# A change to a kernel

A Trainium2 kernel in raw Bass. Each change is traced through the code before it is run; then its result is given, and at the end why.

## The inputs

From the reference program:

~~~python
D_MODEL = 1024
BATCH = 1
SEQ = 512
DEPTH = 2
DEC_BATCH = 8
DEC_SEQ = 1
PAST_LEN = 1024
PAGE_SIZE = 128
N_MIXERS = 2
N_NSA_LAYERS = (DEPTH + 1) // 2
N_SSM_LAYERS = DEPTH // 2
N_HEADS = 16
HEAD_DIM = 64
N_KV_HEADS = 4
GROUP = N_HEADS // N_KV_HEADS
CMP_BLOCK = 32
CMP_STRIDE = 16
CMP_RATIO = CMP_BLOCK // CMP_STRIDE
SEL_BLOCK = 64
TOP_N = 16
WINDOW = 512
Q_CHUNK = 64
ROPE_THETA = 10000.0
Q_W = N_HEADS * HEAD_DIM
KV_W = N_KV_HEADS * HEAD_DIM
IN_W = Q_W + 6 * KV_W + 3 * N_HEADS
SSM_GROUP = 16
SSM_GROUPS = D_MODEL // SSM_GROUP
SSM_STATE = 64
D_FF = 4 * D_MODEL
EPS = 1e-6
NEG = -1e30
FORCE = 1e9
kernel_name = 'nsa_s5_hybrid_decoder_step'
~~~

The reference program's inputs, by name, type and shape:

~~~text
x_prompt: float32 [1, 512, 1024]
x_sample: float32 [8, 1, 1024]
cache_kv_cmp: float32 [1, 80, 128, 2, 4, 64]
cache_kv_sel: float32 [1, 80, 128, 2, 4, 64]
cache_kv_win: float32 [1, 8, 512, 2, 4, 64]
state_ssm: float32 [1, 8, 2, 64, 64]
page_table: int32 [8, 8]
norm_g: float32 [2, 4, 1024]
mlp_w1: float32 [2, 1024, 4096]
mlp_w2: float32 [2, 4096, 1024]
nsa_w_in: float32 [1, 1024, 2608]
nsa_w_o: float32 [1, 1024, 1024]
nsa_cmp_w1: float32 [1, 2, 2048, 64]
nsa_cmp_w2: float32 [1, 2, 64, 64]
nsa_cmp_pe: float32 [1, 2, 32, 64]
s5_a_re: float32 [1, 64, 64]
s5_a_im: float32 [1, 64, 64]
s5_log_dt: float32 [1, 64]
s5_b_re: float32 [1, 64, 64, 16]
s5_b_im: float32 [1, 64, 64, 16]
s5_c_re: float32 [1, 64, 16, 64]
s5_c_im: float32 [1, 64, 16, 64]
s5_d: float32 [1, 1024]
s5_w_glu: float32 [1, 1024, 1024]
s5_b_glu: float32 [1, 1024]
~~~

## The kernel

This version passes the check below. Parts that the changes do not touch are left out, as marked.

~~~python
from contextlib import ExitStack, contextmanager
import numpy as np
import concourse.bass as bass
from concourse import mybir
F32 = mybir.dt.float32
I32 = mybir.dt.int32
ACT = mybir.ActivationFunctionType
ALU = mybir.AluOpType
AX = mybir.AxisListType
P = 128
D = 1024
SEQ = 512
NB = 8
T = SEQ + NB
HALF = T // 2
KD = D // P
QT = SEQ // P
DFF = 4 * D
KF = DFF // P
NH, HD, NKV, GRP = 16, 64, 4, 4
KVW = NKV * HD
ROW = 2 * KVW
PAST, PAGE = 1024, 128
NPAGE = PAST // PAGE
POOL_PAGES = (5 * NB * NPAGE + 3) // 4
WIN = 512
STRIDE = 16
NSUB = PAST // STRIDE
NCS = NSUB - 1
NSUBP = SEQ // STRIDE
NCP = NSUBP - 1
SELB = 64
NSEL = PAST // SELB + 1
SCALE = HD ** -0.5
EPS = 1e-6
BIG = 1e30
G, CH, NS = 64, 16, 64
GP = G // 2
L = 8
NCH = SEQ // L
def constants():
    half = HD // 2
# ... lines 43 to 46 left out
    rows = np.zeros((P, QT + 1, 2, half), np.float32)
# ... lines 48 to 62 left out
    own = np.where(row_b[:, None] == np.arange(NB)[None, :], 0.0, BIG).astype(np.float32)
    group = (np.arange(P)[:, None] // GRP == np.arange(P)[None, :] // GRP).astype(np.float32)
    c0, s0 = np.arange(NCS) * STRIDE, np.arange(NSEL) * SELB
    over = np.zeros((P, NSEL), np.float32)
    over[:NCS] = (c0[:, None] < s0[None] + SELB) & (c0[:, None] + 2 * STRIDE > s0[None])
    blk = np.broadcast_to(np.arange(NSEL, dtype=np.float32), (P, NSEL))
# ... lines 69 to 76 left out
        self.nc, self.ctx, self.dram, self.sems = nc, ctx, dram, []
        self.psum = ctx.enter_context(nc.psum_tensor("psum", [P, 8, 512], F32))
    def buf(self, name, shape, dt=F32, ctx=None):
        return (ctx or self.ctx).enter_context(self.nc.sbuf_tensor(name, shape, dt))
    def place(self, name, shape, offset, dt=F32):
        return self.nc.alloc_sbuf_tensor_at(name, shape, dt, offset=self.base + offset)
    def sem(self, name):
        self.sems.append(self.nc.alloc_semaphore(name=name))
        return self.sems[-1]
# ... lines 86 to 99 left out
def stage_mix_mlp(c, layer, w_mix, x, y, places, first, bias=None, tables=None, outputs=False):
    nc, ps = c.nc, c.psum
# ... lines 102 to 104 left out
    GROUPS_U = DFF // NG
    NCHUNK = KF // CK
# ... lines 107 to 112 left out
    win, win_out = (c.dram[n][0].rearrange("b t s h d -> b t (s h d)") for n in ("cache_kv_win", "kv_win_sample"))
# ... lines 114 to 127 left out
        at = (layer * 4 + which) * KD + k
# ... lines 129 to 202 left out
            def product(n, s, k, src, kk, last):
                h, m = n % 8 // 4, n % 4
                if kk == 0:
                    start_bank(n)
                mm = nc.tensor.matmul(ps[:, n % 8, 0:HALF], w[s][:, k, m * P:(m + 1) * P], src[:, kk, cols(h)],
                                      start=(kk == 0), stop=(kk == last))
                if kk == last:
                    mm.then_inc(filled, 1)
                return mm
# ... lines 212 to 279 left out
            def turn(t, kk, k):
                n = rows_of(t)
                return nc.tensor.transpose(ps[0:n, y_banks[t][kk], k * P:(k + 1) * P],
                                           c.hT[:, kk * 4 + k, t * P:t * P + n], c.ident[:])
# ... lines 284 to 312 left out
            def keep(r, n):
                act.wait_ge(filled, (D0 if r == "down" else 0) + n + 1)
                g, h, m = n // 8, n % 8 // 4, n % 4
                dst, bank = y[:, g * 4 + m, cols(h)], ps[:, n % 8, 0:HALF]
                if r == "mix" and glu:
                    if n >= 4:
                        act.wait_ge(gated, n - 3)
                    nc.scalar.activation(tmp[:, n % 4], bank, ACT.Sigmoid, bias=bias[:, g * 4 + m:g * 4 + m + 1]).then_inc(mix_kept, 1)
                    act.wait_ge(gated, n + 1)
                    square(r, n, dst)
                else:
                    square(r, n, bank)
                    nc.scalar.copy(dst, bank).then_inc(mix_kept if r == "mix" else down_kept, 1)
# ... lines 326 to 481 left out
def stage_project(c):
    nc, ps = c.nc, c.psum
# ... lines 484 to 487 left out
    turned, h_kept, x_kept, preset = c.sem("x_turned"), c.sem("h_kept"), c.sem("x_kept"), c.sem("x_preset")
# ... lines 489 to 492 left out
    landed = [c.sem(f"proj_w_landed{s}") for s in range(2)]
# ... lines 494 to 496 left out
    link, written, parts_kept, parts_summed = c.sem("proj_link"), c.sem("proj_written"), c.sem("proj_parts_kept"), c.sem("proj_parts_summed")
# ... lines 498 to 506 left out
    with ExitStack() as mine:
# ... lines 508 to 513 left out
        sel = c.buf("x_sel", [P, NB], ctx=mine)
        old = c.qz[:, 0].rearrange("p a b x -> p (a b x)")
# ... lines 516 to 519 left out
        with nc.Block() as block:
# ... lines 521 to 704 left out
            def _(dve):
                links = 0
                def linked(ins):
                    nonlocal links
                    links += 1
                    ins.then_inc(link, 1)
                    dve.wait_ge(link, links)
# ... lines 712 to 758 left out
                nc.vector.tensor_copy(c.cols[:], ps[:, 6, 2 * P:2 * P + 2 * KD]).then_inc(s5_kept, 1)
# ... lines 760 to 789 left out
def quad_slot(c, g):
    s = g % RQ
    return c.cmp_raw[:, s] if s < 2 else c.xT[:, 4 * (s - 2):4 * (s - 2) + 4, 0:ROW]
def load_quad(c, sp, g):
    pages = c.dram["cache_kv_cmp"][0].rearrange("g t s h d -> g t (s h d)")
    for j in range(4):
        page = sp.value_load(c.pages[0:1, 4 * g + j:4 * g + j + 1], min_val=0, max_val=POOL_PAGES - 1)
        sp.dma_start(quad_slot(c, g)[:, j, :], pages[bass.ds(page, 1)].rearrange("g t x -> (g t) x"))\
            .then_inc(c.cmp_landed[g % RQ], 16)
def compress_first_loads(c, sp):
    for kv in range(2):
        w = c.dram["nsa_cmp_w1"][0, kv].rearrange("(r t d) e -> r d t e", r=2, d=HD)
        for r in range(2):
            for copy in range(2):
                sp.dma_start(c.cmp_w1[copy * HD:(copy + 1) * HD, kv, :, r], w[r]).then_inc(c.cmp_w_ready, 16)
        for d in range(2):
            sp.dma_start(c.cmp_w2[:, kv, d], c.dram["nsa_cmp_w2"][0, kv]).then_inc(c.cmp_w_ready, 16)
# ... lines 807 to 809 left out
def stage_compress(c):
    nc, ps = c.nc, c.psum
    units, quads = NB // 2 + 1, 4
    steps = 2 * units
    w_ready, landed, pe_turned = c.cmp_w_ready, c.cmp_landed, c.sem("cmp_pe_turned")
    raw, w1, w2, pe_rows = c.cmp_raw, c.cmp_w1, c.cmp_w2, c.cmp_pe_rows
    turned, kept, summed = c.sem("cmp_turned"), [c.sem("cmp_kept_dve"), c.sem("cmp_kept_act")], c.sem("cmp_summed")
    quad_read = c.sem("cmp_quad_read")
    shifted, added, gelued = c.sem("cmp_shifted"), c.sem("cmp_added"), c.sem("cmp_gelued")
    out_filled, out_kept, bias_done, pe_kept = (c.sem(f"cmp_{x}") for x in ("out_filled", "out_kept", "bias_done", "pe_kept"))
# ... lines 820 to 831 stand in the diff
            for e in range(2):
                if (n + 1 - e) // 2 > 0:
                    eng.wait_ge(kept[e], (n + 1 - e) // 2)
        def empty(eng, copy, n):
            i, q, hp = turns[n]
            if n == first[i] + n % 2 and i >= 2:
                eng.wait_ge(summed, i - 1)
            eng.wait_ge(turned, n + 1)
            w = 4 * PAGE // STRIDE
            at = hp * shape_of(i)[0] * w + q * w
            copy(xt[:, i % 2, :, at:at + w], ps[:, n % 3, :].rearrange("p (x t) -> p t x", t=STRIDE)).then_inc(kept[n % 2], 1)
        with nc.Block() as block:
            @block.gpsimd
            def _(pool):
                queries_pool(pool)
            @block.sync
            def _(sp):
# ... lines 849 to 853 left out
            def _(pe):
                new_keys_pe(pe)
                pe.wait_ge(w_ready, 16 * 13)
                nc.tensor.transpose(ps[0:HD, 7, 0:4 * STRIDE], pe_rows[:], c.ident[0:4 * STRIDE, 0:4 * STRIDE]).then_inc(pe_turned, 1)
                def tail(i):
                    kv = i % 2
                    nq, nb, per, nk = shape_of(i)
# ... lines 861 to 864 left out
                    if kv == 0:
                        cols = NKV * nb * nk
                        nc.tensor.matmul(ps[:, 7, 0:cols], w2[:, 0].rearrange("e a f -> e (a f)"), g[:, 0:cols],
                                         start=True, stop=True).then_inc(out_filled, 1)
                    else:
                        for b in range(nb):
                            for h in range(NKV):
                                at = (h * nb + b) * nk
                                mm = nc.tensor.matmul(ps[0:nk, 7, (b * NKV + h) * HD:(b * NKV + h + 1) * HD],
                                                      g[:, at:at + nk], w2[:, 1, 0, :], start=True, stop=True)
                        mm.then_inc(out_filled, 1)
# ... lines 876 to 892 stand in the diff
                    nq, nb, per, nk = shape_of(i)
                    cols = 2 * nb * per
                    if t == 0:
                        wait_kept(pe, first[i + 1])
                        if i < 2:
                            pe.wait_ge(pe_kept, i + 1)
                        if i >= 2:
                            pe.wait_ge(added, i - 1)
                    for z in range(2):
                        n = cols + 2 if i < 2 and z == 0 else cols
                        mm = nc.tensor.matmul(ps[:, 3 + i % 2 * 2 + z, 0:n], w1[z * HD:(z + 1) * HD, i % 2, t].rearrange("p r e -> p (r e)"),
                                              xt[z * HD:(z + 1) * HD, i % 2, t, 0:n], start=(t == 0), stop=(t == STRIDE - 1))
                    if t == STRIDE - 1:
                        pe.drain().then_inc(summed, 1)
# ... lines 907 to 923 left out
            def _(act):
                def finish(i):
                    kv = i % 2
                    nq, nb, per, nk = shape_of(i)
                    cols = NKV * nb * nk
# ... lines 929 to 934 left out
                    for z in range(2):
                        bank = ps[HD:P, 3 + i % 2 * 2 + z, 0:2 * nb * per].rearrange("p (a b n) -> p a b n", a=2, b=nb)
                        for b in range(nb):
                            ins = nc.scalar.activation(t[:, z, :, b], bank[:, :, b, 1:1 + nk], ACT.Identity, bias=bias[HD:P, 1, kv:kv + 1])
                    ins.then_inc(shifted, 1)
# ... lines 940 to 942 left out
                    nc.scalar.activation(gel[:, i % 2, 0:cols], tmp[:, i % 2, 0:cols], ACT.Gelu_apprx_tanh).then_inc(gelued, 1)
                for i in range(steps):
                    for n in range(first[i], first[i + 1]):
                        if n % 2 == 1:
                            empty(act, nc.scalar.copy, n)
                    if i >= 1:
                        finish(i - 1)
                finish(steps - 1)
            @block.vector
            def _(dve):
# ... lines 953 to 963 stand in the diff
                def copy_out(i):
                    u, kv = divmod(i, 2)
                    nq, nb, per, nk = shape_of(i)
                    dve.wait_ge(out_filled, i + 1)
# ... lines 968 to 985 stand in the diff
                    dve.wait_ge(shifted, i + 1)
                    t = tmp[:, i % 2, 0:NKV * nb * nk].rearrange("p (a z b n) -> p z a b n", z=2, a=2, b=nb)
                    for z in range(2):
                        bank = ps[0:HD, 3 + i % 2 * 2 + z, 0:2 * nb * per].rearrange("p (a b n) -> p a b n", a=2, b=nb)
                        for b in range(nb):
                            ins = nc.vector.tensor_add(t[:, z, :, b], bank[:, :, b, 0:nk], t[:, z, :, b])
                    ins.then_inc(added, 1)
# ... lines 993 to 1005 left out
KP = 32
def stage_prompt_attention(c):
    nc, ps = c.nc, c.psum
    NU = NH // 2 * 2 * QT
    LAG, LAG_PV = 3, 5
# ... lines 1011 to 1014 left out
    c_scored, c_masked, c_least, c_subbed, c_exped, c_link, c_weight, c_scaled, c_turned, c_kept = (
        c.sem(f"attc_{x}") for x in ("scored", "masked", "least", "subbed", "exped", "link", "weight", "scaled", "turned", "kept"))
    scored, lowered, exped, recip, weighed = (c.sem(f"att_{x}") for x in ("scored", "lowered", "exped", "recip", "weighed"))
    scaled, turned, kept = ([c.sem(f"att_{x}_{par}") for par in ("even", "odd")] for x in ("scaled", "turned", "kept"))
    o_filled, o_kept = c.sem("att_o_filled"), c.sem("att_o_kept")
    with ExitStack() as mine:
        kT = c.buf("att_kT", [P, 2, NKV, SEQ], ctx=mine)
# ... lines 1022 to 1024 left out
        pT = c.buf("att_pT", [P, 2, 2, QT, SEQ], ctx=mine)
        low = c.buf("att_low", [P, 4, 2], ctx=mine)
        tot = c.buf("att_tot", [P, 4, 2], ctx=mine)
        clow = c.buf("attc_low", [P, NKV, QT * GRP], ctx=mine)
        ctot = c.buf("attc_tot", [P, NKV, QT * GRP], ctx=mine)
        old = c.qT[:].rearrange("p k t -> p (k t)")
# ... lines 1031 to 1038 left out
        with nc.Block() as block:
# ... lines 1040 to 1050 left out
                def turn(n):
                    hp, kind, i = unit(n)
                    for par in range(2):
                        pe.wait_ge(scaled[par], n + 1)
                        if n >= 1:
                            pe.wait_ge(kept[par], n)
                        for j in range(i + 1):
                            mm = nc.tensor.transpose(ps[:, 4 + par, j * P:(j + 1) * P], pr[:, n % PR, par, j * P:(j + 1) * P], c.ident[:])
                        mm.then_inc(turned[par], 1)
# ... lines 1060 to 1182 left out
            def _(act):
# ... lines 1184 to 1199 left out
                for n in range(NU + LAG_PV + 1):
# ... lines 1201 to 1209 left out
                    if 1 <= n <= NU:
# ... lines 1211 to 1214 left out
                        nc.scalar.mul(pr[:, m % PR, 1, 0:w], pr[:, m % PR, 1, 0:w], tot[:, m % 4, 1:2]).then_inc(scaled[1], 1)
# ... lines 1216 to 1219 left out
                    if n % (4 * QT) == QT + 3 and n < NU:
                        h = n // (4 * QT)
                        act.wait_ge(c_turned, h + 1)
                        nc.scalar.copy(pcT[:, h, :], ps[:, 7, :]).then_inc(c_kept, 1)
                    if n >= LAG_PV and (n - LAG_PV) % (2 * QT) == 0 and n > LAG_PV:
                        hp = (n - LAG_PV) // (2 * QT) - 1
                        act.wait_ge(o_filled, 2 * (hp + 1))
                        nc.scalar.copy(c.oT[:, hp, 0:SEQ], ps[:, 6 + hp % 2, :]).then_inc(o_kept, 1)
            @block.gpsimd
            def _(pool):
# ... lines 1230 to 1233 left out
                for w in range(2):
                    rows = slice(w * HD, (w + 1) * HD)
                    ve.tensor_copy(kcz[rows, :, w, 0:NCP], c.kcp[rows]).then_inc(spread, 1)
NKC = PAST // P
NWC = WIN // P
NC_S = NKC + NWC
def sample_query_parts(c):
    nc, ps = c.nc, c.psum
    cleared, put, gates_out, k_turned = c.sem("sq_cleared"), c.sem("sq_put"), c.sem("sq_gates"), c.sem("sq_k_turned")
    k_kept = c.sem("sq_k_kept")
    def pool_part(pool):
# ... lines 1245 to 1247 left out
        nc.gpsimd.memset(c.qz[:], 0.0).then_inc(cleared, 1)
        pool.wait_ge(cleared, 1)
        for which, src in enumerate((c.qT, c.qrT)):
            flat = c.qz[:, which].rearrange("p a b x -> p a (b x)")
            for t in range(KD):
                a, kv2 = t // 4, t // 2 % 2
                for par in range(2):
                    h = 2 * t + par
                    base = flat[kv2 * HD:(kv2 + 1) * HD, a, :]
                    dst = bass.AP(base.tensor, base.offset + h, [list(base.ap[0]), [P + NH, NB]])
                    nc.gpsimd.tensor_copy(dst, src[par * HD:(par + 1) * HD, t, SEQ:T]).then_inc(put, 1)
        pool.wait_ge(gates_out, 16 * NB)
    def pe_part(pe):
        for which in range(2):
            for a in range(2):
                mm = nc.tensor.transpose(ps[:, 6, (which * 2 + a) * NB:(which * 2 + a + 1) * NB],
                                         c.kv[0:NB, QT, 1 + which, a * P:(a + 1) * P], c.ident[0:NB, 0:NB])
        mm.then_inc(k_turned, 1)
    def dve_part(dve):
        dve.wait_ge(k_turned, 1)
        nc.vector.tensor_copy(c.knT[:], ps[:, 6, 0:4 * NB].rearrange("p (w a b) -> p w a b", w=2, a=2)).then_inc(k_kept, 1)
    return pool_part, pe_part, dve_part
def load_first_weights(c, sp):
    sp.dma_start(c.w_first[:], columns(c.dram["nsa_w_o"][0])(0, 0)).then_inc(c.w_first_landed, 16)
def stage_sample_attention(c):
# ... lines 1273 to 1293 stand in the diff
        low = c.buf("sa_low", [P, 3], ctx=mine)
        tot = c.buf("sa_tot", [P, 3], ctx=mine)
        drop = c.buf("sa_drop", [P, 4, NSEL], ctx=mine)
        one = c.buf("sa_one", [P, 4], ctx=mine)
        pc = c.causal[:, 0:2 * P].rearrange("p (i x) -> p i x", i=2)
# ... lines 1299 to 1421 stand in the diff
                def linked(ins):
                    nonlocal links
# ... lines 1424 to 1480 stand in the diff
                        for a in range(2):
                            for bg in range(2):
                                src = ps[kv2 * HD:(kv2 + 1) * HD, 3, (bg * 2 + a) * P:(bg * 2 + a + 1) * P]\
                                    .rearrange("p (q a v j r) -> p a v r j q", a=4, v=2, j=2, r=2)
                                nc.vector.tensor_copy(c.oT[par * HD:(par + 1) * HD, a * 4 + kv2 * 2:a * 4 + kv2 * 2 + 2, SEQ + bg * 4:SEQ + bg * 4 + 4],
                                                      src[:, a, kv2, par]).then_inc(o_kept, 1)
def stage_nsa(c):
    with ExitStack() as outer:
        c.kcs = c.buf("kcs", [P, 2, NB, NCS], ctx=outer)
        c.vcs = c.buf("vcs", [NCS, NB, KVW], ctx=outer)
        c.kcp = c.buf("kcp", [P, NKV, NCP], ctx=outer)
        c.vcp = c.buf("vcp", [NCP, KVW], ctx=outer)
        c.kv_offset = (c.nc.sbuf_base + 31) // 32 * 32
        c.kv = c.buf("kv", [P, QT + 1, 3, ROW], ctx=outer)
        c.gates = c.buf("gates", [P, QT + 1, 3 * NH], ctx=outer)
        c.gates_s = c.buf("gates_s", [P, 3], ctx=outer)
        c.qz = c.buf("qz", [P, 2, 2, NB, P], ctx=outer)
        c.knT = c.buf("knT", [P, 2, 2, NB], ctx=outer)
# ... lines 1499 to 1511 left out
QK = GP // KD
# ... lines 1513 to 1517 left out
    for _ in range(parts - 1):
# ... lines 1519 to 1523 left out
class Chain:
    def __init__(self, c, eng, name):
        self.eng, self.sem, self.n = eng, c.sem(name), 0
    def __call__(self, ins):
        self.n += 1
        ins.then_inc(self.sem, 1)
        self.eng.wait_ge(self.sem, self.n)
# ... lines 1531 to 1533 left out
        self.c, at = c, c.place
# ... lines 1535 to 1608 left out
        c, nc, ps = self.c, self.c.nc, self.c.psum
# ... lines 1610 to 1616 left out
        c, nc, ps = self.c, self.c.nc, self.c.psum
# ... lines 1618 to 1643 left out
        nc, ps = self.c.nc, self.c.psum
# ... lines 1645 to 1655 left out
        nc, ps = self.c.nc, self.c.psum
# ... lines 1657 to 1663 left out
        nc, ps = self.c.nc, self.c.psum
# ... lines 1665 to 1670 left out
        link = Chain(c, dve, "sd_link")
# ... lines 1672 to 1691 left out
        src = z[:, 0]
        for part in split(float(np.log(2.0)), 3):
# ... lines 1694 to 1753 left out
        link = Chain(c, pool, "sd_pool_link")
# ... lines 1755 to 1769 left out
        def product(out, x, i, powers, j, qs, n):
            a = x[:, i, qs].unsqueeze(2).to_broadcast([P, QK, n, CH])
            b = powers[:, j, 0:n, qs].rearrange("p e q -> p q e").unsqueeze(3).to_broadcast([P, QK, n, CH])
            link(ve.tensor_mul(out, a, b))
# ... lines 1774 to 1819 left out
    nc, ps, at = c.nc, c.psum, c.place
# ... lines 1821 to 2085 left out
        c.ident = c.buf("ident", [P, P])
        c.causal = c.buf("causal", [P, SEQ])
        c.cmask = c.buf("cmask", [P, QT * KP])
        c.own = c.buf("own", [P, NB])
        c.group = c.buf("group", [P, P])
        c.over = c.buf("over", [P, NSEL])
        c.blk = c.buf("blk", [P, NSEL])
        c.sign = c.buf("sign", [P, 1])
        c.al = c.buf("al", [P, 2, G + GP])
        c.cols = c.buf("cols", [P, 2 * KD])
# ... lines 2096 to 2100 left out
        c.pages = c.buf("pages", [1, NB * NPAGE], I32)
# ... lines 2102 to 2126 left out
def kernel(**inputs):
# ... lines 2128 to 2131 left out
    for name, value in [*inputs.items(), *constants().items()]:
        a = np.ascontiguousarray(value)
        arrays[f"in_{name}"] = a
        dram[name] = nc.dram_tensor(f"in_{name}", a.shape, mybir.dt.from_np(a.dtype), kind="ExternalInput").ap()
    for name, shape in OUTPUTS:
        dram[name] = nc.dram_tensor(f"out_{name}", shape, F32, kind="ExternalOutput").ap()
# ... lines 2138 to 2140 left out
~~~

## The check

Each version is built for the chip and then run in the instruction-level simulator with its race detector on. The run must end, and the outputs must be finite and agree with the reference within bounds. A version can fail by a data race, a semaphore race, a deadlock, NaN or inf, wrong values, a read of memory that it has not written, or a refusal by the build. The simulator fills memory that was never written with NaN and refuses most reads of bytes that still belong to an earlier tile.

## Change 1, to the kernel above

~~~diff
--- before.py
+++ after.py
@@ -820,12 +820,13 @@
     bias_kept = c.sem("cmp_bias_kept")
     queries_pool, new_keys_pe, new_keys_dve = sample_query_parts(c)
     with ExitStack() as mine:
-        xt = c.buf("cmp_xt", [P, 2, STRIDE, 2 * P + 2], ctx=mine)
+        xt = c.buf("cmp_xt", [P, 2, STRIDE, 2 * P], ctx=mine)
+        PE0 = 2 * NSUBP
         bias = c.buf("cmp_bias", [P, 2, 2], ctx=mine)
         tmp = c.buf("cmp_tmp", [HD, 2, 512], ctx=mine)
         gel = c.buf("cmp_gelu", [HD, 2, 512], ctx=mine)
         def shape_of(i):
-            return (quads, 2, NSUB, NCS) if i // 2 < units - 1 else (1, 1, NSUBP, NCP)
+            return (quads, 2, NSUB, NCS) if i >= 2 else (1, 1, NSUBP, NCP)
         turns = [(i, q, hp) for i in range(steps) for q in range(shape_of(i)[0]) for hp in range(2)]
         first = [min(n for n, x in enumerate(turns) if x[0] == i) for i in range(steps)] + [len(turns)]
         def wait_kept(eng, n):
@@ -876,17 +877,17 @@
                 def turn(n):
                     i, q, hp = turns[n]
                     u, kv = divmod(i, 2)
-                    g = u * quads + q
-                    if u < units - 1 and kv == 0 and hp == 0:
+                    g = (u - 1) * quads + q
+                    if u >= 1 and kv == 0 and hp == 0:
                         pe.wait_ge(landed[g % RQ], 64 * (g // RQ + 1))
                     if n >= 3:
                         wait_kept(pe, n - 2)
                     cols = slice(kv * KVW + hp * P, kv * KVW + hp * P + P)
                     for j in range(4):
-                        src = quad_slot(c, g)[:, j, cols] if u < units - 1 else c.kv[:, j, 0, cols]
+                        src = quad_slot(c, g)[:, j, cols] if u >= 1 else c.kv[:, j, 0, cols]
                         mm = nc.tensor.transpose(ps[:, n % 3, j * P:(j + 1) * P], src, c.ident[:])
                     mm.then_inc(turned, 1)
-                    if u < units - 1 and kv == 1 and hp == 1:
+                    if u >= 1 and kv == 1 and hp == 1:
                         pe.wait_ge(turned, n + 1)
                         pe.sem_inc(quad_read, 1)
                 def product(i, t):
@@ -953,11 +954,11 @@
                 new_keys_dve(dve)
                 dve.wait_ge(pe_turned, 1)
                 for kv in range(2):
-                    nc.vector.tensor_copy(xt[0:HD, kv, :, 2 * P:], ps[0:HD, 7, kv * 2 * STRIDE:(kv + 1) * 2 * STRIDE].rearrange("p (r t) -> p t r", r=2))\
+                    nc.vector.tensor_copy(xt[0:HD, kv, :, PE0:PE0 + 2], ps[0:HD, 7, kv * 2 * STRIDE:(kv + 1) * 2 * STRIDE].rearrange("p (r t) -> p t r", r=2))\
                         .then_inc(pe_kept, 1)
                 def keep_bias(kv):
                     dve.wait_ge(summed, kv + 1)
-                    bank = ps[:, 3 + 2 * kv, 2 * P:2 * P + 2]
+                    bank = ps[:, 3 + 2 * kv, PE0:PE0 + 2]
                     nc.vector.tensor_copy(bias[HD:P, 0, kv:kv + 1], bank[0:HD, 0:1]).then_inc(bias_done, 1)
                     dve.wait_ge(bias_done, kv + 1)
                     nc.vector.tensor_add(bias[HD:P, 1, kv:kv + 1], bank[HD:P, 1:2], bias[HD:P, 0, kv:kv + 1]).then_inc(bias_kept, 1)
@@ -968,18 +969,18 @@
                     bank = ps[:, 7, :]
                     if kv == 0:
                         v = bank[:, 0:NKV * nb * nk].rearrange("p (h b n) -> p h b n", h=NKV, b=nb)
-                        if u == units - 1:
+                        if u == 0:
                             nc.vector.tensor_copy(c.kcp[:], v[:, :, 0, :]).then_inc(out_kept, 1)
                         else:
                             for half in range(2):
                                 for a in range(2):
-                                    ins = nc.vector.tensor_copy(c.kcs[half * HD:(half + 1) * HD, a, 2 * u:2 * u + 2, :],
+                                    ins = nc.vector.tensor_copy(c.kcs[half * HD:(half + 1) * HD, a, 2 * u - 2:2 * u, :],
                                                                 v[half * HD:(half + 1) * HD, 2 * a + half])
                             ins.then_inc(out_kept, 1)
-                    elif u == units - 1:
+                    elif u == 0:
                         nc.vector.tensor_copy(c.vcp[0:nk, :], bank[0:nk, 0:KVW]).then_inc(out_kept, 1)
                     else:
-                        nc.vector.tensor_copy(c.vcs[0:nk, 2 * u:2 * u + 2, :],
+                        nc.vector.tensor_copy(c.vcs[0:nk, 2 * u - 2:2 * u, :],
                                               bank[0:nk, :].rearrange("p (b x) -> p b x", b=2)).then_inc(out_kept, 1)
                 def add(i):
                     nq, nb, per, nk = shape_of(i)
@@ -1273,21 +1274,20 @@
     nc, ps = c.nc, c.psum
     sel_pages = c.dram["cache_kv_sel"][0].rearrange("g t s h d -> g t (s h d)")
     win = c.dram["cache_kv_win"][0].rearrange("b (c t) s h d -> b t c (s h d)", t=P)
-    RS = NB
-    landed = [[c.sem(f"sa_{kv}_landed{s}") for s in range(RS)] for kv in "kv"]
+    PARTS = (2, 0, 1)
+    k_landed = [[[c.sem(f"sa_k_landed_{j}_{part}_{e}") for e in ("sp", "pool")] for part in range(3)] for j in range(2)]
+    v_landed = [c.sem(f"sa_v_landed{b}") for b in range(NB)]
     v_read = c.sem("sa_v_read")
-    turned, kept, scored, s_done = c.sem("sa_turned"), c.sem("sa_kept"), c.sem("sa_scored"), c.sem("sa_scores_done")
-    link, exped, a_ready = c.sem("sa_link"), c.sem("sa_exp"), c.sem("sa_exp_ready")
-    imp_in, imp_out, p_turn, p_kept, o_done, o_kept, o_rows = (
-        c.sem(f"sa_{x}") for x in ("imp_in", "imp_out", "p_turned", "p_kept", "o_done", "o_kept", "o_rows"))
+    turned, kept, scored, s_done = c.sem("sa_turned"), [c.sem("sa_kept_act"), c.sem("sa_kept_dve")], c.sem("sa_scored"), c.sem("sa_scores_done")
+    link = c.sem("sa_link")
+    low_ready, exped, weighed = ([c.sem(f"sa_{x}_{w}") for w in ("cmp", "win", "sel")] for x in ("low", "exped", "weighed"))
+    imp_in, imp_out, o_done, o_kept, o_rows = (c.sem(f"sa_{x}") for x in ("imp_in", "imp_out", "o_done", "o_kept", "o_rows"))
+    p_turned, p_kept = ([c.sem(f"sa_p_{x}_{w}") for w in ("cmp", "win", "sel")] for x in ("turned", "kept"))
     with ExitStack() as mine:
         slot = NC_S * KVW * 4
         raw = [nc.alloc_sbuf_tensor_at(f"sa_raw{s}", [P, NC_S, KVW], F32, offset=c.kv_offset + s * slot) for s in range(2)]
-        raw += [c.buf(f"sa_raw{s}", [P, NC_S, KVW], ctx=mine) for s in range(2, RS)]
-        def wait_landed(eng, n):
-            kv, b = divmod(n, NB)
-            eng.wait_ge(landed[kv][n % RS], 16 * (NPAGE + 1) * (b // RS + 1))
-        kT = c.buf("sa_kT", [P, 4, 512], ctx=mine)
+        raw += [c.buf(f"sa_raw{s}", [P, NC_S, KVW], ctx=mine) for s in range(2, NB)]
+        kT = c.buf("sa_kT", [P, 8, 512], ctx=mine)
         s_sel = c.buf("sa_s_sel", [P, PAST + NB], ctx=mine)
         s_win = c.buf("sa_s_win", [P, WIN + NB], ctx=mine)
         s_cmp = c.buf("sa_s_cmp", [P, NCS], ctx=mine)
@@ -1299,123 +1299,166 @@
         pT = kT[:, 0:3, :].rearrange("p q (j x) -> p (q j) x", x=P)
         pn = c.causal[0:NB, 2 * P:4 * P].rearrange("p (i x) -> p i x", i=2)
         o_r = c.buf("sa_o_rows", [P, 2, KVW], ctx=mine)
-        ngroup = NB * 3 * 2
-        def load(eng, n):
-            kv, b = divmod(n, NB)
-            s, cols = n % RS, slice(kv * KVW, (kv + 1) * KVW)
-            if n >= RS:
-                m = n - RS
-                if m < NB:
-                    eng.wait_ge(turned, 6 * (m + 1))
-                else:
-                    eng.wait_ge(v_read, m - NB + 1)
-            for j in range(NPAGE):
-                at = b * NPAGE + j
-                page = eng.value_load(c.pages[0:1, at:at + 1], min_val=0, max_val=POOL_PAGES - 1)
-                rows = sel_pages[bass.ds(page, 1), :, :].rearrange("g t x -> (g t) x")
-                eng.dma_start(raw[s][:, j, :], rows[:, cols]).then_inc(landed[kv][s], 16)
-            eng.dma_start(raw[s][:, NKC:, :], win[b, :, :, cols]).then_inc(landed[kv][s], 16)
+        NSET = 12
+        OUT = (2, 5)
+        def load_page(eng, dst, b, j, kv, sem):
+            at = b * NPAGE + j
+            page = eng.value_load(c.pages[0:1, at:at + 1], min_val=0, max_val=POOL_PAGES - 1)
+            rows = sel_pages[bass.ds(page, 1), :, :].rearrange("g t x -> (g t) x")
+            eng.dma_start(dst, rows[:, kv * KVW:(kv + 1) * KVW]).then_inc(sem, 16)
+        def load_k(eng, j, part, q):
+            b = 2 * q + j
+            s = raw[j * 4 + q]
+            if part == 2:
+                eng.dma_start(s[:, NKC:, :], win[b, :, :, 0:KVW]).then_inc(k_landed[j][part][q % 2], 16)
+            else:
+                for i in range(4):
+                    load_page(eng, s[:, part * 4 + i, :], b, part * 4 + i, 0, k_landed[j][part][q % 2])
+        def load_v(eng, b):
+            eng.wait_ge(turned, 24 * (b // 4 + 1))
+            eng.dma_start(raw[b][:, NKC:, :], win[b, :, :, KVW:]).then_inc(v_landed[b], 16)
+            for i in range(NPAGE):
+                load_page(eng, raw[b][:, i, :], b, i, 1, v_landed[b])
+        def group(n):
+            g, q = divmod(n, 4)
+            j, r = divmod(g, 6)
+            return j, PARTS[r // 2], r % 2, q
         with nc.Block() as block:
             @block.sync
             def _(sp):
-                for n in range(NB):
-                    load(sp, n)
-                wait_landed(sp, 2 * NB - 2)
+                for j in range(2):
+                    for part in PARTS:
+                        for q in (0, 2):
+                            load_k(sp, j, part, q)
+                for b in (0, 1, 4, 6):
+                    load_v(sp, b)
                 load_first_weights(c, sp)
             @block.gpsimd
             def _(pool):
-                for n in range(NB, 2 * NB):
-                    load(pool, n)
+                for j in range(2):
+                    for part in PARTS:
+                        for q in (1, 3):
+                            load_k(pool, j, part, q)
+                for b in (2, 5, 7):
+                    load_v(pool, b)
             @block.tensor
             def _(pe):
-                for a in range(2):
-                    for b in range(NB):
-                        nc.tensor.matmul(ps[:, 6, 0:NCS], c.qz[:, 0, a, b, :], c.kcs[:, a, b, :],
-                                         start=(a == 0 and b == 0), stop=(a == 1 and b == NB - 1))
+                def tile(w, a, b):
+                    q = b // 2
+                    return c.qz[:, w, a, b, 32 * q:32 * q + 32]
+                for j in range(2):
+                    for a in range(2):
+                        for q in range(4):
+                            b = 2 * q + j
+                            nc.tensor.matmul(ps[32 * q:32 * q + 32, 6, 0:NCS], tile(0, a, b), c.kcs[:, a, b, :],
+                                             start=(j == 0 and a == 0), stop=(j == 1 and a == 1), tile_position=(0, 32 * q))
                 for w in range(2):
-                    for a in range(2):
-                        for b in range(NB):
-                            mm = nc.tensor.matmul(ps[:, 7, w * NB:(w + 1) * NB], c.qz[:, 1, a, b, :], c.knT[:, w, a, :],
-                                                  start=(a == 0 and b == 0), stop=(a == 1 and b == NB - 1))
+                    for j in range(2):
+                        for a in range(2):
+                            for q in range(4):
+                                b = 2 * q + j
+                                mm = nc.tensor.matmul(ps[32 * q:32 * q + 32, 7, w * NB:(w + 1) * NB], tile(1, a, b), c.knT[:, w, a, :],
+                                                      start=(j == 0 and a == 0), stop=(j == 1 and a == 1), tile_position=(0, 32 * q))
                 mm.then_inc(s_done, 1)
-                def product(n):
-                    b, r = divmod(n, 6)
-                    part, a = divmod(r, 2)
-                    pe.wait_ge(kept, n + 1)
-                    nc.tensor.matmul(ps[:, part, :], c.qz[:, 1, a, b, :], kT[:, n % 4, :],
-                                     start=(b == 0 and a == 0), stop=(b == NB - 1 and a == 1)).then_inc(scored, 1)
-                for n in range(ngroup + 2):
-                    if n < ngroup:
-                        b, r = divmod(n, 6)
-                        part, a = divmod(r, 2)
-                        if r == 0:
-                            wait_landed(pe, b)
-                        if n >= 3:
-                            pe.wait_ge(kept, n - 2)
-                        for j in range(4):
-                            mm = nc.tensor.transpose(ps[:, 3 + n % 3, j * P:(j + 1) * P],
-                                                     raw[b % RS][:, part * 4 + j, a * P:(a + 1) * P], c.ident[:])
-                        mm.then_inc(turned, 1)
-                    if n >= 2:
-                        product(n - 2)
-                pe.wait_ge(imp_in, 1)
-                nc.tensor.transpose(ps[0:NCS, 3, 0:P], s_cmp[:], c.ident[:]).then_inc(imp_out, 1)
-                pe.wait_ge(imp_in, 2)
-                nc.tensor.matmul(ps[:, 3, P:P + NSEL], pc[0:NCS, 0, :], c.over[0:NCS, :], start=True, stop=True).then_inc(imp_out, 1)
-                pe.wait_ge(imp_in, 3)
-                nc.tensor.matmul(ps[:, 4, 0:NSEL], c.group[:], drop[:, 0, :], start=True, stop=True).then_inc(imp_out, 1)
-                pe.wait_ge(a_ready, 4)
-                nc.tensor.transpose(ps[0:NCS, 5, 0:P], s_cmp[:], c.ident[:]).then_inc(p_turn, 1)
-                pe.wait_ge(a_ready, 6)
-                for q in range(3):
-                    if q == 1:
-                        pe.wait_ge(p_kept, 1)
-                    for j in range(4):
-                        src = s_sel[:, (q * 4 + j) * P:(q * 4 + j + 1) * P] if q < 2 else s_win[:, j * P:(j + 1) * P]
-                        mm = nc.tensor.transpose(ps[:, (3, 4, 2)[q], j * P:(j + 1) * P], src, c.ident[:])
-                    mm.then_inc(p_turn, 1)
-                for w in range(2):
-                    src = s_win[:, WIN:] if w else s_sel[:, PAST:]
-                    mm = nc.tensor.transpose(ps[0:NB, 6, w * P:(w + 1) * P], src, c.ident[:])
-                mm.then_inc(p_turn, 1)
-                pe.wait_ge(p_kept, 5)
+                def turn(n):
+                    j, part, a, q = group(n)
+                    if a == 0 and q == 0:
+                        for e in range(2):
+                            pe.wait_ge(k_landed[j][part][e], 16 * (2 if part == 2 else 8))
+                    if n >= 3:
+                        pe.wait_ge(kept[(n - 3) % 2], (n - 3) // 2 + 1)
+                    for i in range(4):
+                        mm = nc.tensor.transpose(ps[:, 3 + n % 3, i * P:(i + 1) * P],
+                                                 raw[j * 4 + q][:, part * 4 + i, a * P:(a + 1) * P], c.ident[:])
+                    mm.then_inc(turned, 1)
+                def products(g):
+                    for e in range(2):
+                        pe.wait_ge(kept[e], 2 * (g + 1))
+                    for q in range(4):
+                        n = 4 * g + q
+                        j, part, a, _ = group(n)
+                        mm = nc.tensor.matmul(ps[32 * q:32 * q + 32, part, :], tile(1, a, 2 * q + j), kT[:, n % 8, :],
+                                              start=(j == 0 and a == 0), stop=(j == 1 and a == 1), tile_position=(0, 32 * q))
+                    mm.then_inc(scored, 4)
+                for g in range(NSET):
+                    for q in range(4):
+                        turn(4 * g + q)
+                        if q == 1 and g >= 1:
+                            products(g - 1)
+                    if g == 3:
+                        pe.wait_ge(imp_in, 1)
+                        nc.tensor.transpose(ps[0:NCS, 6, 0:P], s_cmp[:], c.ident[:]).then_inc(imp_out, 1)
+                    if g == 5:
+                        pe.wait_ge(imp_in, 2)
+                        nc.tensor.matmul(ps[:, 6, P:P + NSEL], pc[0:NCS, 0, :], c.over[0:NCS, :], start=True, stop=True).then_inc(imp_out, 1)
+                    if g == 7:
+                        pe.wait_ge(imp_in, 3)
+                        nc.tensor.matmul(ps[:, 7, 0:NSEL], c.group[:], drop[:, 0, :], start=True, stop=True).then_inc(imp_out, 1)
+                    if g == 8:
+                        pe.wait_ge(weighed[0], 1)
+                        nc.tensor.transpose(ps[0:NCS, 7, P:2 * P], s_cmp[:], c.ident[:]).then_inc(p_turned[0], 1)
+                products(NSET - 1)
+                def turn_p(w, src, new, bank, at):
+                    for i in range(4):
+                        mm = nc.tensor.transpose(ps[:, bank, i * P:(i + 1) * P], src[:, (at + i) * P:(at + i + 1) * P], c.ident[:])
+                    if new is not None:
+                        mm = nc.tensor.transpose(ps[0:NB, 7, (1 + w) * P:(2 + w) * P], new, c.ident[:])
+                    mm.then_inc(p_turned[w], 1)
+                pe.wait_ge(p_kept[0], 1)
+                pe.wait_ge(weighed[1], 1)
+                turn_p(1, s_win, s_win[:, WIN:], 6, 0)
+                pe.wait_ge(weighed[2], 1)
+                for h in range(2):
+                    turn_p(2, s_sel, s_sel[:, PAST:] if h == 1 else None, 3 + h, 4 * h)
                 for bg in range(2):
                     for q in range(4):
-                        wait_landed(pe, NB + bg * 4 + q)
-                    for j in range(NC_S + 3):
+                        pe.wait_ge(v_landed[bg * 4 + q], 16 * (NPAGE + 1))
+                    if bg == 0:
+                        pe.wait_ge(p_kept[1], 2)
+                    for i in range(NC_S + 3):
+                        if i == 6 and bg == 0:
+                            pe.wait_ge(p_kept[2], 3)
                         for q in range(4):
                             b = bg * 4 + q
-                            out, heads = ps[32 * q:32 * q + NH, bg, 0:KVW], slice(b * NH, (b + 1) * NH)
-                            if j == 0:
+                            out, heads = ps[32 * q:32 * q + NH, OUT[bg], 0:KVW], slice(b * NH, (b + 1) * NH)
+                            if i == 0:
                                 lhs, rhs = pc[0:NCS, 1, heads], c.vcs[0:NCS, b, :]
-                            elif j < 3:
-                                lhs, rhs = pn[:, j - 1, heads], c.kv[0:NB, QT, j, KVW:]
+                            elif i == 1:
+                                lhs, rhs = pn[:, 1, heads], c.kv[0:NB, QT, 2, KVW:]
+                            elif i < 6:
+                                lhs, rhs = pT[:, NKC + i - 2, heads], raw[b][:, NKC + i - 2, :]
+                            elif i == 6:
+                                lhs, rhs = pn[:, 0, heads], c.kv[0:NB, QT, 1, KVW:]
                             else:
-                                lhs, rhs = pT[:, j - 3, heads], raw[(NB + b) % RS][:, j - 3, :]
-                            mm = nc.tensor.matmul(out, lhs, rhs, start=(j == 0), stop=(j == NC_S + 2), tile_position=(0, 32 * q))
-                            if j == NC_S + 2:
+                                lhs, rhs = pT[:, i - 7, heads], raw[b][:, i - 7, :]
+                            mm = nc.tensor.matmul(out, lhs, rhs, start=(i == 0), stop=(i == NC_S + 2), tile_position=(0, 32 * q))
+                            if i == NC_S + 2:
                                 mm.then_inc(v_read, 1)
                 pe.wait_ge(o_rows, 9)
                 for bg in range(2):
                     for a in range(2):
                         mm = nc.tensor.transpose(ps[:, 3, (bg * 2 + a) * P:(bg * 2 + a + 1) * P], o_r[:, bg, a * P:(a + 1) * P], c.ident[:])
                 mm.then_inc(o_done, 1)
+            def keep(eng, copy, n):
+                eng.wait_ge(turned, n + 1)
+                if n >= 8:
+                    eng.wait_ge(scored, 4 * (n // 4 - 1))
+                copy(kT[:, n % 8, :], ps[:, 3 + n % 3, :]).then_inc(kept[n % 2], 1)
             @block.scalar
             def _(act):
-                for n in range(0, ngroup, 2):
-                    act.wait_ge(turned, n + 1)
-                    if n >= 4:
-                        act.wait_ge(scored, n - 3)
-                    nc.scalar.copy(kT[:, n % 4, :], ps[:, 3 + n % 3, :]).then_inc(kept, 1)
-                    if n + 1 < ngroup:
-                        act.wait_ge(turned, n + 2)
-                        if n + 1 >= 4:
-                            act.wait_ge(scored, n - 2)
-                        nc.scalar.copy(kT[:, (n + 1) % 4, :], ps[:, 3 + (n + 1) % 3, :]).then_inc(kept, 1)
-                for w, s in enumerate((s_cmp, s_win, s_sel)):
-                    act.wait_ge(a_ready, w + 1)
+                def weights(w, s):
+                    act.wait_ge(low_ready[w], 1)
                     nc.scalar.activation(s[:], s[:], ACT.Exp, scale=-1.0, bias=low[:, w:w + 1],
-                                         accum_out=tot[:, w:w + 1]).then_inc(exped, 1)
+                                         accum_out=tot[:, w:w + 1]).then_inc(exped[w], 1)
+                for n in range(0, 4 * NSET, 2):
+                    keep(act, nc.scalar.copy, n)
+                    if n == 6:
+                        weights(0, s_cmp)
+                    if n == 26:
+                        load_v(act, 3)
+                    if n == 42:
+                        weights(1, s_win)
+                weights(2, s_sel)
             @block.vector
             def _(dve):
                 links = 0
@@ -1424,57 +1467,72 @@
                     links += 1
                     ins.then_inc(link, 1)
                     dve.wait_ge(link, links)
-                def weigh(w, s, signal=None):
+                def weigh(w, s):
                     gate = c.gates_s[:, (0, 2, 1)[w]:(0, 2, 1)[w] + 1]
-                    return nc.vector.tensor_scalar(s[:], s[:], tot[:, w:w + 1], gate, ALU.mult, ALU.mult)
-                dve.wait_ge(s_done, 1)
-                linked(nc.vector.tensor_copy(s_cmp[:], ps[:, 6, 0:NCS]))
-                linked(nc.vector.tensor_copy(one[:, 0:1], ps[:, 7, 0:1]))
-                linked(nc.vector.tensor_add(s_sel[:, PAST:], ps[:, 7, 0:NB], c.own[:]))
-                linked(nc.vector.tensor_add(s_win[:, WIN:], ps[:, 7, NB:2 * NB], c.own[:]))
-                nc.vector.tensor_reduce(low[:, 0:1], s_cmp[:], AX.X, ALU.min).then_inc(a_ready, 1)
-                dve.wait_ge(exped, 1)
-                linked(nc.vector.reciprocal(tot[:, 0:1], tot[:, 0:1]))
-                nc.vector.tensor_scalar(s_cmp[:], s_cmp[:], tot[:, 0:1], None, ALU.mult).then_inc(imp_in, 1)
-                dve.wait_ge(scored, ngroup)
-                linked(nc.vector.tensor_copy(s_win[:, 0:WIN], ps[:, 2, :]))
-                nc.vector.tensor_reduce(low[:, 1:2], s_win[:], AX.X, ALU.min).then_inc(a_ready, 1)
-                dve.wait_ge(imp_out, 1)
-                nc.vector.tensor_copy(pc[0:NCS, 0, :], ps[0:NCS, 3, 0:P]).then_inc(imp_in, 1)
-                dve.wait_ge(imp_out, 2)
-                nc.vector.tensor_copy(drop[:, 0, :], ps[:, 3, P:P + NSEL]).then_inc(imp_in, 1)
-                dve.wait_ge(imp_out, 3)
+                    dve.wait_ge(exped[w], 1)
+                    linked(nc.vector.reciprocal(tot[:, w:w + 1], tot[:, w:w + 1]))
+                    nc.vector.tensor_scalar(s[:], s[:], tot[:, w:w + 1], gate, ALU.mult, ALU.mult).then_inc(weighed[w], 1)
                 imp, eq, at = drop[:, 1, :], drop[:, 2, :], drop[:, 3, :]
-                linked(nc.vector.tensor_copy(imp, ps[:, 4, 0:NSEL]))
-                linked(nc.vector.tensor_reduce(one[:, 1:2], imp[:, 1:NSEL - 2], AX.X, ALU.min))
-                linked(nc.vector.tensor_scalar(eq[:, 1:NSEL - 2], imp[:, 1:NSEL - 2], one[:, 1:2], None, ALU.is_equal))
-                linked(nc.vector.tensor_mul(at[:, 1:NSEL - 2], eq[:, 1:NSEL - 2], c.blk[:, 1:NSEL - 2]))
-                linked(nc.vector.tensor_reduce(one[:, 2:3], at[:, 1:NSEL - 2], AX.X, ALU.max))
-                linked(nc.vector.tensor_scalar(eq, c.blk[:], one[:, 2:3], BIG, ALU.is_equal, ALU.mult))
-                for half in range(2):
+                def importance():
+                    dve.wait_ge(imp_out, 3)
+                    linked(nc.vector.tensor_copy(imp, ps[:, 7, 0:NSEL]))
+                    linked(nc.vector.tensor_reduce(one[:, 1:2], imp[:, 1:NSEL - 2], AX.X, ALU.min))
+                    linked(nc.vector.tensor_scalar(eq[:, 1:NSEL - 2], imp[:, 1:NSEL - 2], one[:, 1:2], None, ALU.is_equal))
+                    linked(nc.vector.tensor_mul(at[:, 1:NSEL - 2], eq[:, 1:NSEL - 2], c.blk[:, 1:NSEL - 2]))
+                    linked(nc.vector.tensor_reduce(one[:, 2:3], at[:, 1:NSEL - 2], AX.X, ALU.max))
+                    linked(nc.vector.tensor_scalar(eq, c.blk[:], one[:, 2:3], BIG, ALU.is_equal, ALU.mult))
+                def select(half):
                     linked(nc.vector.tensor_add(s_sel[:, half * 512:(half + 1) * 512].rearrange("p (n x) -> p n x", x=SELB),
                                                 ps[:, half, :].rearrange("p (n x) -> p n x", x=SELB),
                                                 eq[:, half * 8:half * 8 + 8].unsqueeze(2).to_broadcast([P, 8, SELB])))
-                nc.vector.tensor_reduce(low[:, 2:3], s_sel[:], AX.X, ALU.min).then_inc(a_ready, 1)
-                nc.vector.tensor_scalar(s_cmp[:], s_cmp[:], c.gates_s[:, 0:1], None, ALU.mult).then_inc(a_ready, 1)
-                for w, s in ((1, s_win), (2, s_sel)):
-                    dve.wait_ge(exped, w + 1)
-                    linked(nc.vector.reciprocal(tot[:, w:w + 1], tot[:, w:w + 1]))
-                    weigh(w, s).then_inc(a_ready, 1)
-                dve.wait_ge(p_turn, 1)
-                nc.vector.tensor_copy(pc[0:NCS, 1, :], ps[0:NCS, 5, 0:P]).then_inc(p_kept, 1)
-                for q in range(3):
-                    dve.wait_ge(p_turn, 2 + q)
-                    nc.vector.tensor_copy(pT[:, q * 4:q * 4 + 4, :],
-                                          ps[:, (3, 4, 2)[q], :].rearrange("p (j x) -> p j x", x=P)).then_inc(p_kept, 1)
-                dve.wait_ge(p_turn, 5)
-                nc.vector.tensor_copy(pn[:], ps[0:NB, 6, 0:2 * P].rearrange("p (w x) -> p w x", w=2)).then_inc(p_kept, 1)
+                dve.wait_ge(s_done, 1)
+                linked(nc.vector.tensor_copy(s_cmp[:], ps[:, 6, 0:NCS]))
+                linked(nc.vector.tensor_add(s_sel[:, PAST:], ps[:, 7, 0:NB], c.own[:]))
+                linked(nc.vector.tensor_add(s_win[:, WIN:], ps[:, 7, NB:2 * NB], c.own[:]))
+                nc.vector.tensor_reduce(low[:, 0:1], s_cmp[:], AX.X, ALU.min).then_inc(low_ready[0], 1)
+                for n in range(1, 4 * NSET, 2):
+                    keep(dve, nc.vector.tensor_copy, n)
+                    if n == 4 * 2 + 3:
+                        dve.wait_ge(exped[0], 1)
+                        linked(nc.vector.reciprocal(tot[:, 0:1], tot[:, 0:1]))
+                        nc.vector.tensor_scalar(s_cmp[:], s_cmp[:], tot[:, 0:1], None, ALU.mult).then_inc(imp_in, 1)
+                    if n == 4 * 4 + 3:
+                        dve.wait_ge(imp_out, 1)
+                        nc.vector.tensor_copy(pc[0:NCS, 0, :], ps[0:NCS, 6, 0:P]).then_inc(imp_in, 1)
+                        dve.wait_ge(imp_in, 2)
+                        nc.vector.tensor_scalar(s_cmp[:], s_cmp[:], c.gates_s[:, 0:1], None, ALU.mult).then_inc(weighed[0], 1)
+                    if n == 4 * 6 + 3:
+                        dve.wait_ge(imp_out, 2)
+                        nc.vector.tensor_copy(drop[:, 0, :], ps[:, 6, P:P + NSEL]).then_inc(imp_in, 1)
+                    if n == 4 * 8 + 3:
+                        importance()
+                    if n == 4 * 9 + 3:
+                        dve.wait_ge(p_turned[0], 1)
+                        nc.vector.tensor_copy(pc[0:NCS, 1, :], ps[0:NCS, 7, P:2 * P]).then_inc(p_kept[0], 1)
+                        dve.wait_ge(scored, 4 * 8)
+                        linked(nc.vector.tensor_copy(s_win[:, 0:WIN], ps[:, 2, :]))
+                        nc.vector.tensor_reduce(low[:, 1:2], s_win[:], AX.X, ALU.min).then_inc(low_ready[1], 1)
+                    if n == 4 * 10 + 3:
+                        dve.wait_ge(scored, 4 * 10)
+                        select(0)
+                weigh(1, s_win)
+                dve.wait_ge(scored, 4 * 12)
+                select(1)
+                nc.vector.tensor_reduce(low[:, 2:3], s_sel[:], AX.X, ALU.min).then_inc(low_ready[2], 1)
+                dve.wait_ge(p_turned[1], 1)
+                nc.vector.tensor_copy(pT[:, NKC:NC_S, :], ps[:, 6, :].rearrange("p (i x) -> p i x", x=P)).then_inc(p_kept[1], 1)
+                nc.vector.tensor_copy(pn[:, 1, :], ps[0:NB, 7, 2 * P:3 * P]).then_inc(p_kept[1], 1)
+                weigh(2, s_sel)
+                for h in range(2):
+                    dve.wait_ge(p_turned[2], h + 1)
+                    nc.vector.tensor_copy(pT[:, 4 * h:4 * h + 4, :], ps[:, 3 + h, :].rearrange("p (i x) -> p i x", x=P)).then_inc(p_kept[2], 1)
+                nc.vector.tensor_copy(pn[:, 0, :], ps[0:NB, 7, 3 * P:4 * P]).then_inc(p_kept[2], 1)
                 nc.vector.memset(o_r[:], 0.0).then_inc(o_rows, 1)
                 dve.wait_ge(o_rows, 1)
                 for b in range(NB):
                     dve.wait_ge(v_read, 4 * (b // 4 + 1))
                     rows = slice(32 * (b % 4), 32 * (b % 4) + NH)
-                    nc.vector.tensor_copy(o_r[rows, b // 4, :], ps[rows, b // 4, 0:KVW]).then_inc(o_rows, 1)
+                    nc.vector.tensor_copy(o_r[rows, b // 4, :], ps[rows, OUT[b // 4], 0:KVW]).then_inc(o_rows, 1)
                 dve.wait_ge(o_done, 1)
                 for kv2 in range(2):
                     for par in range(2):
~~~

### Trace

1. The hunks, in order:
- Compress sizes: `xt` shrinks to 2*P columns, `PE0 = 64`, and the prompt unit moves from the last unit to unit 0.
- Compress PE `turn`: `g = (u-1)*quads+q`, and the conditions become `u >= 1`.
- Compress DVE: the pe columns and bias bank columns become 64:66; `kcs`/`vcs` are written at 2u-2:2u; `kcp`/`vcp` at u == 0.
- Sample attention names: new semaphores, all eight `raw` kept, `kT` 4 to 8 slots.
- Loads: K split over SP and Pool; V over SP, Pool and ACT.
- PE: 32-column score tiles, 12 groups of 4 turns, importance work at g = 3, 5, 7, new probability turns (the first at g = 8), output banks 2 and 5.
- ACT and DVE: alternating `keep`, softmax work placed between the copies.

2. Does the smaller `xt` hold everything? For i<2, shape is (1,1,32,31): `w` = 32, `at` = 0 or 32, data in columns 0:64. `n = cols + 2` = 66, and z=0 reads partitions 0:64, where the DVE puts the pe rows at 64:66. For i>=2 the largest `at` is 128+96 = 224, ending at 256. It fits.

3. Can i=2 overwrite columns 64:66 too soon? `first` = 0,2,4,12,20..., and `n == first[i] + n % 2` makes each engine's first copy wait `summed` >= i-1. For i=2 that is product 0 drained; for i=3 it is product 1. Closed. Bias reads bank 3 or 5 at 64:66, which the 66-column product writes.

4. Quad and output indices: u=1..4 gives g=0..15, so slots and `landed` counts follow load order; u=0 reads `c.kv`. `kcs[2u-2:2u]` covers 0:8. The lines interleaving turns with products are left out.

5. Score tiles: batches 2q and 2q+1 own columns 32q..32q+31 of `qz`, and the rest of each b's columns is zero. For each quadrant, start is at j=0,a=0 and stop at j=1,a=1. The Trainium skill's PSUM page says `first_mm` clears bits per bank and quadrant, so interleaved q are independent. Bank 7's w=1 start clears bits only; the w=0 sums are complete.

6. K loads: `k_landed[j][part][e]` gets 2 DMAs for part 2 (32) and 8 otherwise (128), as waited. V: `load_v(b)` waits `turned` 24 for b<4 (raw 0..3, groups 0..5) and 48 for the rest. Nine DMAs give 144 on each `v_landed`. The sets (0,1,4,6), (2,5,7), 3 cover all eight. The removed `wait_landed(sp, 14)` preceded only `load_first_weights`; `w_first`'s placement is left out.

7. Turn and keep: n=3 waits `kept[0]` 1; n=15 waits `kept[0]` 7, the copy of n=12; n=47 waits `kept[0]` 23, the copy of n=44. For slot reuse, n=8 waits `scored` 4 (group 0), n=24 waits 20 (group 4), and n=47 waits 40 (group 9, n=39). `products(g)` waits 2(g+1) on both parities. Each parity has one incrementing engine. `mm.then_inc(scored, 4)` is new: the skill's overview lists compute increments as 1, but no printed line shows a refusal of 4. This stays a smaller risk.

8. Is there a cycle through the inserted work? PE g=3 waits `imp_in` 1, set after DVE n=11, which needs ACT's Exp after n=6 and `low_ready[0]` before the loop. PE g=5 waits 2 (DVE n=19, needs `imp_out` 1 from g=3). PE g=7 waits 3 (DVE n=27, needs `imp_out` 2 from g=5). DVE n=39 waits `p_turned[0]` (g=8) and `scored` 32 (products 7 in g=8). DVE n=43 waits 40 (products 9 in g=10). ACT after n=42 waits `low_ready[1]`, set at n=39. No cycle.

9. Part completion: j=1 groups are 6,7 for bank 2, 8,9 for bank 0, 10,11 for bank 1. Thresholds 32, 40 and 48 match.

10. Bank 6: the DVE copy of `s_cmp` precedes the g=3 transpose through `imp_in` 1; the read of columns 0:128 precedes the g=5 product through `imp_in` 2; the `drop` read precedes `turn_p(1)` in DVE order before `weighed[1]`. Closed.

11. Bank 7: g=7 writes `ps[:, 7, 0:NSEL]` and increments `imp_out` to 3. The reader is `importance()` at n=35: `dve.wait_ge(imp_out, 3)`, then `tensor_copy(imp, ps[:, 7, 0:NSEL])`. At g=8 the PE issues `transpose(ps[0:NCS, 7, P:2 * P], s_cmp[:] ...)` after `wait_ge(weighed[0], 1)`. Does that wait put the transpose after the read? `weighed[0]` comes from n=19, sixteen turns earlier, so no. Does the DVE read wait for the transpose? `keep` at n=35 waits `turned` 36, which turn 35 gives before the transpose is issued; `p_turned[0]` is waited only at n=39. Nothing orders the two either way. The write covers partitions 0:63 and the read 0:128, so quadrants 0 and 1 of bank 7 are shared.

12. Do disjoint columns save it? The skill's PSUM page says a TensorE write and a VectorE read of one bank and quadrant collide even at disjoint columns, and that guarding is by bank and quadrant. In typical timing, the 512-column copy at n=35 gives the transpose time to finish first, but no semaphore expresses that. By contrast, `p_kept[0]` is waited before the next bank 7 writes, which use other columns.

13. Tail: `pT[:, 8:12]` is `kT` slot 2, last read in group 10, before `p_turned[1]`. The second `pn` write into bank 7 waits `weighed[2]`, after the DVE read of 2P:3P. Banks 3 and 4 are free after products 11. Banks 2 and 5 were read before their new writes. `p_kept[1]` 2 and `p_kept[2]` 3 match; i runs 0..14 and blocks 8..11 then 0..7 match `raw`. `o_rows` reaches 9.

14. Space: `kT` grows 8192 bytes; the stage total cannot be formed from printed buffers.

15. Values, counts and slots trace cleanly. The one open fault is the unordered pair on bank 7 between the g=8 transpose and the n=35 read. It is a hazard that ordinary timing may hide on a chip. The increment of 4 and the unknown space total rank below it. The forecast is a race on that PSUM bank.

Verdict before the run: it fails with a data race (chance of passing: 42 in 100).

### Result

The version failed with a data race.

~~~text
PsumBankConflict: PSUM bank conflict (core 0): DVE READ(psum) and the earlier PE WRITE(psum) both use PSUM bank 7, partitions 0-31, and nothing orders them: the earlier instruction is PE instruction #1872 and engine DVE is only synchronized with PE instructions through #1871.
Prior Instruction I-7944 :  PE Matmult wait:S[sa_weighed_cmp]>=1 out=[dt.float32@psum_set+3712:[[4096, 63], [1, 128]]] in=[dt.float32@ident_set:[[128, 128], [1, 128]], dt.float32@sa_s_cmp_set:[[63, 128], [1, 63]]] start_tensor_calc=True stop_tensor_calc=True is_transpose=True tile_size=(128, 64) tile_position=(0, 0)  update:S[sa_p_turned_cmp]++1
Current Instruction I-8460 : DVE TensorCopy wait:S[sa_imp_out]>=3 out=[dt.float32@sa_drop_set+17:[[68, 128], [1, 17]]] in=[dt.float32@psum_set+3584:[[4096, 128], [1, 17]]]  update:S[sa_link]++1
~~~

## Trying a fix

Step 11 of the trace found this fault: the PE Matmult is the `g == 8` transpose behind `sa_weighed_cmp` >= 1, and the DVE TensorCopy behind `sa_imp_out` >= 3 is the bank 7 read in `importance()`. The transpose must wait for a signal from that read.

~~~diff
--- before.py
+++ after.py
@@ -1397,4 +1397,5 @@
                     if g == 8:
                         pe.wait_ge(weighed[0], 1)
+                        pe.wait_ge(imp_in, 4)
                         nc.tensor.transpose(ps[0:NCS, 7, P:2 * P], s_cmp[:], c.ident[:]).then_inc(p_turned[0], 1)
                 products(NSET - 1)
@@ -1476,5 +1477,6 @@
                 def importance():
                     dve.wait_ge(imp_out, 3)
-                    linked(nc.vector.tensor_copy(imp, ps[:, 7, 0:NSEL]))
+                    nc.vector.tensor_copy(imp, ps[:, 7, 0:NSEL]).then_inc(imp_in, 1)
+                    dve.wait_ge(imp_in, 4)
                     linked(nc.vector.tensor_reduce(one[:, 1:2], imp[:, 1:NSEL - 2], AX.X, ALU.min))
                     linked(nc.vector.tensor_scalar(eq[:, 1:NSEL - 2], imp[:, 1:NSEL - 2], one[:, 1:2], None, ALU.is_equal))
~~~

The read now raises `imp_in` to 4, and the transpose waits for it. The DVE wait replaces the `linked` one, so the next reduction still sees `imp`. There is no cycle: the copy needs `turned` 36, `scored` 28 and `imp_out` 3, all issued before the new PE wait. The fourth increment follows the wait for 3 through `imp_out`. No space is added. Another fault hidden behind the first, in the tail or in left-out lines, is the main risk. Chance of passing: 84 in 100.

The patched version failed with a data race.

~~~text
RaceCondition: Single-core race (core 0)
WRITE(l0_w0_49) without proper synchronization with prior op READ(sa_s_sel) which is PE instruction #1950, but this WRITE is only synchronized with PE instructions through #1932. The current op is SDMA packets on HWDGE queue of SP (qSPDynamicHW) engines 0,1,2,3,4,5,6,7,8,9,10,11,12,13,14,15 (#197 on engine 0).
Prior Instruction I-8048 :  PE Matmult out=[dt.float32@psum_set+3968:[[4096, 8], [1, 128]]] in=[dt.float32@ident_set:[[128, 128], [1, 128]], dt.float32@sa_s_sel_set+1024:[[1032, 128], [1, 8]]] start_tensor_calc=True stop_tensor_calc=True is_transpose=True tile_size=(128, 32) tile_position=(0, 0)  update:S[sa_p_turned_sel]++1
[cut]
~~~

### A second try, on top of the first

The bank 7 pair is gone; the run now shows a second fault that it hid. An SP DMA writes `l0_w0_49`, likely the buffer of `load_first_weights`, over `sa_s_sel`, which PE #1950 reads: the `turn_p(2, ...)` transpose of `s_sel[:, PAST:]`. From #1872, three groups of 16 transposes and 4 products end at #1932, turn 47, so SP knows only `turned` 48 from `load_v`. Doubling `kT` moved `s_sel` and the buffers behind it up 8192 bytes, likely into that destination, and no wait guards the prefetch. The message is cut after the first instruction. The DMA must follow every use of those buffers, up to the last transposes of `o_r`. `o_done` marks that. Shrinking `kT` would undo part of the change, and another placement rests on unprinted offsets.

~~~diff
--- before.py
+++ after.py
@@ -1333,4 +1333,5 @@
                 for b in (0, 1, 4, 6):
                     load_v(sp, b)
+                sp.wait_ge(o_done, 1)
                 load_first_weights(c, sp)
             @block.gpsimd
~~~

`o_done` follows all PE reads of the stage's buffers, the V landings and, through `o_rows` 9, the DVE and ACT work on the scores, so the DMA finds every one of them finished. SP has issued its four V loads before it waits, and nothing printed before `o_done` needs the first weights, so no cycle appears. The unprinted placement and later stages could still hide another overlap or a wrong value. Chance of passing: 85 in 100.

The patched version passed the check.

The patched version passed, so both reported pairs are ordered and no further fault showed; it was not run on a chip. Both patches cure by ordering. The first makes the PE wait for the DVE within `g == 8`. The second gives up overlapping the first weight load with the probability and V products. Whether a signal earlier than `o_done` would do rests on the left-out placement of `w_first`, at which the second cause guessed.

## Why change 1 failed

The rule for the first pair is the Trainium skill's PSUM page's: guard by bank and quadrant. Before the change the two had different banks: the importance product went to bank 4 and the weight transpose to bank 5, behind `a_ready` 4.

By that page an overlap on a chip raises `PSUM_COLLISION` and can corrupt the read. Not run on a chip.

The rule for the second pair is that a DMA into bytes shared with a live buffer that another engine's instructions use must be issued behind a wait or a barrier that shows those uses complete. The `turned` count of 48 covers the PE only through the last key transpose, which comes before the probability transposes. The old `wait_landed(sp, 2 * NB - 2)` did not cover the probability transposes either: the V load behind it waited for `turned` 42. So the protection was likely the placement, which the larger `kT` changed.

The trace in hindsight. The forecast was right. Steps 11 and 12 decided it and hold: the pair on bank 7, and the bank and quadrant rule.

Step 12's remark that the transpose has "time to finish first" is a guess about timing; the message reports only the missing order. The doubt in step 7 about `then_inc(scored, 4)` is settled for build and simulator, since the patched version passed with it. The doubt in step 14 about the space total is settled for the build, but not the question of where the extra bytes push the later buffers. Step 6 saw that a wait before `load_first_weights` had gone and left the placement of `w_first` open; the second race lay there. Step 15 is therefore wrong to call the bank 7 pair "The one open fault". Step 4 leaves the interleaving of turns with products to unprinted lines.

To carry over. When a small PE result is moved into a PSUM bank that still holds another result for VectorE, check that the PE waits for a semaphore raised by that VectorE read or by a later VectorE compute instruction or drain, or that the read waits for the new write. Disjoint columns in a shared quadrant are no protection. When a buffer grows, check also which prefetch destinations the buffers behind it now reach.
